# A change to a kernel

A Trainium2 kernel in Tile. Each change is traced through the code before it is run; then its result is given, and at the end why.

## The inputs

From the reference program:

~~~python
D_MODEL = 1024
BATCH = 1
SEQ = 1024
DEPTH = 1
CHUNK = 64
Q_BLOCK = 128
GDN_HEADS = D_MODEL // 256
GDN_DK = 128
GDN_DV = 128
GDN_WIDTH = GDN_HEADS * GDN_DV
FOX_HEADS = D_MODEL // 128
FOX_DH = 64
FOX_WIDTH = FOX_HEADS * FOX_DH
CONV_W = 4
D_FF = 4 * D_MODEL
D_PLE = 256
LN_EPS = 1e-5
NORM_EPS = 1e-6
ALPHA = (2.0 * DEPTH) ** 0.25
BETA_INIT = (8.0 * DEPTH) ** -0.25
GDN_QK = GDN_HEADS * GDN_DK
GDN_QKV = 2 * GDN_QK + GDN_WIDTH
OFF_Z = GDN_QKV
OFF_BETA = OFF_Z + GDN_WIDTH
OFF_A = OFF_BETA + GDN_HEADS
OFF_FOX = OFF_A + GDN_HEADS
OFF_F = OFF_FOX + 3 * FOX_WIDTH
D_IN = OFF_F + FOX_HEADS
kernel_name = 'hybrid_gdn_fox_deepnorm_block'
_first_inputs = setup_inputs
_narrow_inputs = setup_inputs
~~~

The reference program's inputs, by name, type and shape:

~~~text
x: float32 [1, 1024, 1024]
p: float32 [1, 1, 1024, 256]
ln_in_g: float32 [1024]
ln_in_b: float32 [1024]
w_in: float32 [1, 1024, 3600]
conv_w: float32 [1, 4, 1536]
a_log: float32 [1, 4]
dt_bias: float32 [1, 4]
gdn_norm_g: float32 [1, 128]
b_f: float32 [1, 8]
fox_norm_g: float32 [1, 64]
w_out: float32 [1, 1024, 1024]
ln1_g: float32 [1, 1024]
ln1_b: float32 [1, 1024]
w_up: float32 [1, 1024, 4096]
w_down: float32 [1, 4096, 1024]
w_ple: float32 [1, 256, 1024]
w_ple_gate: float32 [1, 1024, 1024]
b_ple_gate: float32 [1, 1024]
ln2_g: float32 [1, 1024]
ln2_b: float32 [1, 1024]
~~~

## The kernel

This version passes the check below. Parts that the changes do not touch are left out, as marked.

~~~python
from contextlib import ExitStack
import concourse.bass as bass
import concourse.tile as tile
from concourse import mybir
from concourse.masks import make_identity
from concourse._compat import with_exitstack
F32 = mybir.dt.float32
F32R = mybir.dt.float32r
BF16 = mybir.dt.bfloat16
I32 = mybir.dt.int32
AF = mybir.ActivationFunctionType
ALU = mybir.AluOpType
P = 128
T = 1024
D = 1024
NT = T // P
NK = D // P
GH = 4
FH = 8
DH = 64
# ... lines 21 to 24 left out
LN_EPS = 1e-5
NORM_EPS = 1e-6
BIG = 1.0e30
def _sl(i, n=P):
    return slice(i * n, (i + 1) * n)
@with_exitstack
def tile_block(ctx: ExitStack, tc: tile.TileContext, x, p, ln_in_g, ln_in_b, w_in, conv_w, a_log, dt_bias,
# ... lines 32 to 34 left out
    PS = bass.MemoryType.PSUM
    x, p, out = x[0], p[0, 0], out[0]
    w_in, conv_w, a_log, dt_bias = w_in[0], conv_w[0], a_log[0], dt_bias[0]
    w_out, w_up, w_down, w_ple, w_ple_gate = w_out[0], w_up[0], w_down[0], w_ple[0], w_ple_gate[0]
    def tt(eng, o, a, b, op):
        eng.tensor_tensor(out=o, in0=a, in1=b, op=op)
    def stt(o, a, s, b, op0, op1):
        nc.vector.scalar_tensor_tensor(out=o, in0=a, scalar=s, in1=b, op0=op0, op1=op1)
    def split_lo(eng, lo, src, hi):
        eng.tensor_tensor(out=lo, in0=src, in1=hi.bitcast(F32), op=ALU.subtract)
    cpool = ctx.enter_context(tc.tile_pool(name="const", bufs=1))
    spool = ctx.enter_context(tc.tile_pool(name="small", bufs=2))
    ast = ExitStack()
    apool = ast.enter_context(tc.tile_pool(name="act", bufs=1, reuse_waits="tile"))
    def rsqrt(y, v):
        n = v.shape[-1]
        a = spool.tile([P, 64], F32, tag="nwt", name="nwt")[:, :n]
        nc.vector.tensor_scalar(out=y.bitcast(I32), in0=v.bitcast(I32), scalar1=1, scalar2=None,
                                op0=ALU.logical_shift_right)
        nc.vector.tensor_scalar(out=y.bitcast(I32), in0=y.bitcast(I32), scalar1=-1.0,
                                scalar2=float(0x5F3759DF), op0=ALU.mult, op1=ALU.add)
        if n == 1:
            nc.vector.tensor_scalar(out=a, in0=v, scalar1=-0.5, scalar2=None, op0=ALU.mult)
            b = spool.tile([P, 1], F32, tag="nwb", name="nwb")
            for _ in range(3):
                stt(b, y, y, a, ALU.mult, ALU.mult)
                stt(y, b, 1.5, y, ALU.add, ALU.mult)
            return
        for _ in range(3):
            tt(nc.vector, a, y, y, ALU.mult)
            stt(a, a, -0.5, v, ALU.mult, ALU.mult)
            stt(y, a, 1.5, y, ALU.add, ALU.mult)
# ... lines 67 to 80 left out
        act_hi.append(apool.tile([P, 4, NK, P], F32R, tag=f"act_hi{n}", name=f"act_hi{n}"))
        act_lo.append(apool.tile([P, 4, NK, P], F32R, tag=f"act_lo{n}", name=f"act_lo{n}"))
# ... lines 83 to 107 left out
    wst = ExitStack()
    wpool = wst.enter_context(tc.tile_pool(name="wstream", bufs=2, reuse_waits="tile"))
    def ln_stats(xt, i=None, st=None):
        if st is None:
            st = spool.tile([P, 2, 6], F32, tag="st", name="st")
        for i in range(2) if i is None else (i,):
            nc.vector.bn_stats(out=st[:, i, :], in_=xt[:, _sl(i, 512)])
        return st
    def ln_rows(xt, g_b, b_b, o, how="dve", st=None):
        st = ln_stats(xt) if st is None else st
        mv = spool.tile([P, 2], F32, tag="mv", name="mv")
        nc.vector.bn_aggr(out=mv, in_=st)
        ve = spool.tile([P, 2], F32, tag="ve", name="ve")
        nc.vector.tensor_scalar(out=ve[:, 0:1], in0=mv[:, 1:2], scalar1=LN_EPS, scalar2=None, op0=ALU.add)
        rsqrt(ve[:, 1:2], ve[:, 0:1])
        if how == "dve":
            stt(o, xt, mv[:, 0:1], g_b, ALU.subtract, ALU.mult)
            for i in range(2):
                cs = _sl(i, 512)
                stt(o[:, cs], o[:, cs], ve[:, 1:2], b_b[:, cs], ALU.mult, ALU.add)
        else:
            stt(ve[:, 0:1], mv[:, 0:1], -1.0, ve[:, 1:2], ALU.mult, ALU.mult)
            nc.scalar.activation(out=o, in_=xt, func=AF.Identity, scale=ve[:, 1:2], bias=ve[:, 0:1])
            tt(nc.vector if how == "spread" else nc.gpsimd, o, o, g_b, ALU.mult)
            tt(nc.gpsimd, o, o, b_b, ALU.add)
    def to_act(src, t):
        for half in range(2):
# ... lines 135 to 137 left out
            hi = act_hi[t // 4][:, t % 4, half * 4:half * 4 + 4]
            nc.scalar.copy(out=hi, in_=ps)
            split_lo(nc.vector, act_lo[t // 4][:, t % 4, half * 4:half * 4 + 4], ps, hi)
    pdst = ExitStack()
    psd = pdst.enter_context(tc.tile_pool(name="psd", bufs=3, space=PS))
    pxs = ExitStack()
    psx = pxs.enter_context(tc.tile_pool(name="psa", bufs=5, space=PS, reuse_waits="tile"))
    def pj(name):
        return psd.tile([P, 512], F32, tag="pj", name=name)
    def sm(name):
        return psx.tile([P, 512], F32, tag="sm", name=name)
    def load_w(src, name):
        raw = wpool.tile([P, NK, P], F32, tag="w_raw", name=name + "_raw")
        nc.sync.dma_start(out=raw, in_=src.rearrange("(k q) c -> q k c", q=P))
        wh = wpool.tile([P, NK, P], F32R, tag="w_hi", name=name + "_hi")
        wl = wpool.tile([P, NK, P], F32R, tag="w_lo", name=name + "_lo")
        nc.scalar.copy(out=wh, in_=raw)
        split_lo(nc.gpsimd, wl, raw, wh)
        return wh, wl
    def w_split(src, name, eng):
        raw = wpool.tile([P, NK, P], F32, tag="w_raw", name=name + "_raw").rearrange("q a b -> q (a b)")
        nc.sync.dma_start(out=raw, in_=src)
        wh = wpool.tile([P, NK, P], F32R, tag="w_hi", name=name + "_hi").rearrange("q a b -> q (a b)")
        wl = wpool.tile([P, NK, P], F32R, tag="w_lo", name=name + "_lo").rearrange("q a b -> q (a b)")
        nc.scalar.copy(out=wh, in_=raw)
# ... lines 163 to 176 left out
    with tc.tile_pool(name="start", bufs=2, reuse_waits="tile") as stp:
# ... lines 178 to 205 left out
        def load_wv(k0):
            for k in range(k0, k0 + 4):
                raw = stp.tile([P, 520], F32, tag="wv_raw", name=f"wvr{k}", bufs=4)
# ... lines 209 to 217 left out
        def ple_prep(half):
            for k in range(2):
# ... lines 220 to 222 left out
                hi = pth[:, k, _sl(half, 512)]
# ... lines 224 to 270 left out
        ps = sm("ps_cols")
# ... lines 272 to 276 left out
    def col_stage(kp):
# ... lines 278 to 313 left out
        ps = sm("ps_cum")
        nc.tensor.matmul(ps[:, 0:96], upper, lgf, start=True, stop=True)
        nc.tensor.matmul(ps[:, 128:224], ones, lgf, start=True, stop=True)
        rows = kp.tile([P, P], F32, tag="rows", name="rows", bufs=1)
# ... lines 318 to 329 left out
        rv = rows[:, 32:96].rearrange("q (h t) -> q h t", t=8)
# ... lines 331 to 333 left out
        rt = kp.tile([P, P], F32, tag="rt", name="rt", bufs=1)
        nc.vector.tensor_copy(out=rt, in_=ps2[:, 0:P])
        nc.sync.dma_start(out=row_spill, in_=rt)
    with tc.tile_pool(name="colst", bufs=1, side="right") as kp:
        col_stage(kp)
    pxs.close()
    cst = ExitStack()
    cp = cst.enter_context(tc.tile_pool(name="conv", bufs=2, reuse_waits="tile"))
    def conv_silu(col, ti):
        edge = spool.tile([P, 3], F32, tag="edge", name="edge")
        for n, ps in proj_ch(col, f"g{ti}"):
            o = cp.tile([P, 512], F32, tag="cv", name="cv", bufs=3)
# ... lines 346 to 353 left out
            th = cp.tile([P, 512], F32, tag="th", name="th", bufs=3)
# ... lines 355 to 361 left out
    def fox_proj(pr):
        for w in range(2):
            for n, ps in proj_ch(2056 + w * 512 + pr * P, f"f{'qk'[w]}{pr}"):
                st = cp.tile([P, 512], F32, tag="cv", name="fst", bufs=3)
# ... lines 366 to 371 left out
        for n, ps in proj_ch(1536 + h * P, f"gz{h}"):
            sz = cp.tile([P, 512], F32, tag="cv", name="sz", bufs=3)
# ... lines 374 to 379 left out
    gst = ExitStack()
    gp = gst.enter_context(tc.tile_pool(name="gdn", bufs=2, reuse_waits="tile"))
    gr = gst.enter_context(tc.tile_pool(name="gdnr", bufs=2, side="right", reuse_waits="tile"))
    psx = pxs.enter_context(tc.tile_pool(name="psg", bufs=5, space=PS, reuse_waits="tile"))
# ... lines 384 to 391 left out
    def gdn_a(hp):
# ... lines 393 to 398 left out
        for h in hs:
            c = H[h]
            c["ka"] = gr.tile([P, 3, 8, P], F32, tag="ka", name=f"ka{h}", bufs=2)
# ... lines 402 to 421 left out
                        nc.tensor.transpose(ps[:, i], c["ka"][:, w, half * 4 + i], ident)
# ... lines 423 to 427 left out
        rr = gr.tile([P, 32], F32, tag="rr", name=f"rr{hp}")
# ... lines 429 to 444 left out
                    nc.tensor.matmul(ps[:, i], c["ka"][:, 0, ch], c["ka"][:, 0:2, ch], start=True, stop=True)
# ... lines 446 to 484 left out
    def gdn_b(hp):
        hs = (2 * hp, 2 * hp + 1)
        for lvl in range(2):
            for half in range(2):
# ... lines 489 to 498 left out
                for h in hs:
                    c, pm = H[h], pms[h]
                    tm, ttm = c["tm"], c["ttm"]
                    if lvl == 0:
                        ps1 = sm("ps_tp").rearrange("q (c i) -> q c i", i=P)
                        for i in range(4):
                            nc.tensor.matmul(ps1[:, i], ttm[:, half * 4 + i], pm[:, i], start=True, stop=True)
                    ps2 = sm("ps_ttp").rearrange("q (c i) -> q c i", i=P)
                    for i in range(4):
                        nc.tensor.matmul(ps2[:, i], pm[:, i], ttm[:, half * 4 + i], start=True, stop=True)
                    if lvl == 0:
                        tt(nc.vector, tm[:, cs], tm[:, cs], ps1, ALU.subtract)
                    tt(nc.vector, ttm[:, cs], ttm[:, cs], ps2, ALU.subtract)
    def gdn_chain(hp):
# ... lines 513 to 516 left out
        for ch in range(8):
            if ch:
                for h in hs:
                    c = H[h]
                    ps = sm("ps_ks")
                    nc.tensor.matmul(ps[:, 0:P], c["ka"][:, 0, ch], S[h], start=True, stop=True)
                    stt(c["vb"][:, ch], ps[:, 0:P], neg[:, h * 8 + ch:h * 8 + ch + 1], c["vb"][:, ch], ALU.mult, ALU.add)
            for h in hs:
                c = H[h]
                ps = sm("ps_vn")
# ... lines 527 to 529 left out
            if ch:
                for h in hs:
                    pss[h] = sm("ps_o")
                    nc.tensor.matmul(pss[h][:, 0:P], H[h]["qd"][:, ch], S[h], start=True, stop=False)
            if ch < 7:
                for h in hs:
                    c = H[h]
                    ps = sm("ps_s")
# ... lines 538 to 540 left out
                    else:
                        stt(S[h], S[h], egl[:, h * 8 + ch:h * 8 + ch + 1], ps[:, 0:P], ALU.mult, ALU.add)
            for h in hs:
                c = H[h]
                ps = sm("ps_o") if ch == 0 else pss[h]
                nc.tensor.matmul(ps[:, 0:P], c["ka"][:, 2, ch], vn[h], start=(ch == 0), stop=True)
                nc.scalar.activation(out=c["vb"][:, ch], in_=ps[:, 0:P], func=AF.Copy, scale=c["rq"][:, ch:ch + 1])
# ... lines 548 to 557 left out
        rsqrt(ro, ssf)
        for j, h in enumerate(hs):
            vb = H[h]["vb"]
            for half in range(2):
                cs = slice(half * 4, half * 4 + 4)
                tt(nc.vector if half else nc.gpsimd, vb[:, cs], vb[:, cs],
                   ro[:, 8 * j + half * 4:8 * j + half * 4 + 4].unsqueeze(2).to_broadcast([P, 4, P]), ALU.mult)
# ... lines 565 to 584 left out
    gst.close()
    pxs.close()
    fst = ExitStack()
    fp = fst.enter_context(tc.tile_pool(name="fox", bufs=2, reuse_waits="tile"))
    fh = [fst.enter_context(tc.tile_pool(name=f"foxh{j}", bufs=1, reuse_waits="tile")) for j in range(2)]
    fvp = fst.enter_context(tc.tile_pool(name="foxv", bufs=2, reuse_waits="tile"))
    frs = ExitStack()
    fr = frs.enter_context(tc.tile_pool(name="foxr", bufs=2, side="right", reuse_waits="tile"))
    psf = pxs.enter_context(tc.tile_pool(name="psf", bufs=2, space=PS, reuse_waits="tile"))
    def fox_load(h):
        pr, j = h // 2, h % 2
        raw = [fp.tile([P, T], F32, tag="qk_raw", name=f"qkr{h}_{w}", bufs=2) for w in range(2)]
        for w in range(2):
            for half in range(2):
                nc.sync.dma_start(out=raw[w][_sl(half, 64)], in_=qk_spill[w, pr, _sl(j, 64), :])
        qa = fh[j].tile([P, T], F32R, tag="qa", name=f"qa{h}")
        ka = fh[j].tile([P, T], F32R, tag="ka", name=f"ka{h}")
        kl = fh[j].tile([P, T], F32R, tag="kl", name=f"kl{h}")
        nc.scalar.copy(out=qa, in_=raw[0])
        split_lo(nc.vector, qa[64:128], raw[0][64:128], qa[64:128])
        nc.gpsimd.tensor_copy(out=ka, in_=raw[1])
        split_lo(nc.gpsimd, kl, raw[1], ka)
        cb = fh[j].tile([P, T], F32, tag="cb", name=f"cb{h}")
        nc.sync.dma_start(out=cb, in_=row_spill[32 + h * 8:40 + h * 8, :].rearrange("c i -> (c i)").partition_broadcast(P))
        return qa, ka, kl, cb
    def fox_values(pr):
        raw = fp.tile([P, 8, 2, DH], F32, tag="qk_raw", name=f"vr{pr}", bufs=2)
        nc.sync.dma_start(out=raw.rearrange("q t a d -> q t (a d)"),
                          in_=v_spill[:, _sl(pr)].rearrange("(t q) c -> q t c", q=P))
        va = []
        for j in range(2):
            va.append(fvp.tile([P, 8, 2, DH], F32R, tag="va", name=f"va{pr}_{j}", bufs=3))
            nc.scalar.copy(out=va[j][:, :, 0], in_=raw[:, :, j])
            split_lo(nc.gpsimd, va[j][:, :, 1], raw[:, :, j], va[j][:, :, 0])
        return va
    heads, pairs, tiles = {}, {}, {}
    def fox_a(h, r):
        j = h % 2
        qa, ka, kl, cb = heads[h]
        W = (r + 1) * P
        s = tiles[h, r] = fr.tile([P, T], F32, tag="s", name="s", bufs=2)
        m = fr.tile([P, 2], F32, tag="m", name="m", bufs=4)
        cut = min(W, 512) if W != 640 else 384
        for i, (n0, n1) in enumerate([(0, max(cut, 256)), (cut, W)][:1 + (W > 512)]):
            e = min(W, n1)
            diag = n0 <= r * P < n1
            ps = psf.tile([P, 512], F32, tag="sc", name="ps_sc")
            nc.tensor.matmul(ps[:, :n1 - n0], qa[:, _sl(r)], ka[:, n0:n1], start=True, stop=False)
            nc.tensor.matmul(ps[:, :n1 - n0], qa[:, _sl(r)], kl[:, n0:n1], start=False, stop=not diag)
            if diag:
                nc.tensor.matmul(ps[:, r * P - n0:(r + 1) * P - n0], identb, mask_f, start=False, stop=True)
            nc.vector.tensor_tensor_reduce(out=s[:, n0:e], in0=ps[:, :e - n0], in1=cb[:, n0:e], scale=1.0,
                                           scalar=3.0e38 if i == 0 else m[:, 0:1],
                                           op0=ALU.add, op1=ALU.min, accum_out=m[:, i:i + 1])
        nc.scalar.activation(out=s[:, :W], in_=s[:, :W], func=AF.Exp, bias=m[:, i:i + 1], scale=-1.0,
                             accum_out=pairs[h // 2][2][:, r, j:j + 1])
    def fox_b(h, r):
        g, rr = r // 2, r % 2
        nk = 2 * g + 2
        s = tiles.pop((h, r))
        if rr == 0:
            kmax = 4 if g < 2 else 8
            pool = fvp if kmax == 4 else fr
            pth = pool.tile([P, kmax, 2, P], F32R, tag=f"pt_hi{kmax}", name=f"pth{h}_{g}", bufs=1)
            ptl = pool.tile([P, kmax, 2, P], F32R, tag=f"pt_lo{kmax}", name=f"ptl{h}_{g}", bufs=1)
# ... lines 650 to 653 left out
        for k0 in range(0, r + 1, 4):
            kn = min(4, r + 1 - k0)
            pt = psf.tile([P, 512], F32, tag="pt", name="ps_pt").rearrange("q (c i) -> q c i", i=P)
            for i in range(kn):
                nc.tensor.transpose(pt[:, i], s[:, _sl(k0 + i)], ident)
            hi = pth[:, k0:k0 + kn, rr]
            nc.scalar.copy(out=hi, in_=pt[:, :kn])
            split_lo(nc.vector, ptl[:, k0:k0 + kn, rr], pt[:, :kn], hi)
    def fox_c(h, g):
        j = h % 2
        nk = 2 * g + 2
        va, osb, _ = pairs[h // 2]
        pth, ptl = tiles.pop((h, "c", g))
        po = psf.tile([P, 512], F32, tag="av", name="ps_av", bufs=1)
        for kb in range(nk):
            for i, pt in enumerate((pth, ptl)):
                nc.tensor.matmul(po[:, 0:256], va[j][:, kb].rearrange("q a d -> q (a d)"),
# ... lines 671 to 673 left out
        nc.scalar.copy(out=ot, in_=po[:, 0:256])
# ... lines 675 to 679 left out
    def fox_pair(pr):
        _, osb, ls = pairs[pr]
# ... lines 682 to 693 left out
        rsqrt(fn, ss)
        tt(nc.vector, fn, fn, lsf, ALU.mult)
        tt(nc.gpsimd, o16, o16, fn.unsqueeze(2).to_broadcast([P, 16, DH]), ALU.mult)
    def fox_out(pr):
        osb = pairs[pr][1]
        for half in range(2):
# ... lines 700 to 703 left out
            hi = act_hi[half][:, :, 4 + pr]
            nc.scalar.activation(out=hi, in_=ps, func=AF.Copy, scale=fox_g)
            stt(act_lo[half][:, :, 4 + pr], ps, fox_g, hi.bitcast(F32), ALU.mult, ALU.subtract)
# ... lines 707 to 711 left out
    def gdn_mix(h):
        o = fp.tile([P, 8, P], F32, tag="qk_raw", name=f"o{h}", bufs=2)
        nc.sync.dma_start(out=o.rearrange("q c i -> q (c i)"), in_=o_spill[h])
        for half in range(2):
            s = cp.tile([P, 512], F32, tag="cv", name="szl", bufs=3)
# ... lines 717 to 720 left out
            stt(s, ps, gdn_gh, s, ALU.mult, ALU.mult)
            hi = act_hi[half][:, :, h]
            s = s.rearrange("q (t i) -> q t i", i=P)
            nc.scalar.copy(out=hi, in_=s)
            split_lo(nc.gpsimd, act_lo[half][:, :, h], s, hi)
# ... lines 726 to 731 left out
    for i in range(n + 12):
# ... lines 733 to 738 left out
                gdn_mix((h - 6) * 2 + r // 4)
        if 1 <= i <= n:
            h, r = steps[i - 1]
            fox_b(h, r)
            if r % 2:
                tiles[h, "c", r // 2] = tiles.pop((h, "p"))
        if 2 <= i < n + 2:
            h, r = steps[i - 2]
            if r % 2:
                fox_c(h, r // 2)
                if r == 7 and h % 2:
                    fox_pair(h // 2)
                    later[max(i + 8, n - 14 + 4 * (h // 2))] = h // 2
        if i in later:
            fox_out(later[i])
    frs.close()
    pxs.close()
    h1_spill = tc.dram_tile([T, D], F32, name="h1_spill")
    acc_spill = tc.dram_tile([T, D], F32, name="acc_spill")
# ... lines 758 to 769 stand in the diff
    def w_tiles(name):
        places = [(wpool, t, 2) for t in ("w_hi", "w_lo") * 2]
        places += [(fh[0], t, 1) for t in ("qa", "ka", "kl", "cb")]
        places += [(fp, "qk_raw", 2)] * 2 + [(fh[1], t, 1) for t in ("qa", "ka", "kl", "cb")] + [(fvp, "va", 3)] * 2
        keys = [(n, k2, part) for n in range(2) for k2 in range(4) for part in range(2)]
        return {key: pool.tile([P, 2, 512], F32R, tag=tag, name=f"{name}_{i}", bufs=bufs)
                for i, (key, (pool, tag, bufs)) in enumerate(zip(keys, places))}
    def load_half(w, n, tiles, name):
        out = []
        for k2 in range(NK // 2):
            raw = wpool.tile([P, NK, P], F32, tag="w_raw", name=name + "_raw").rearrange("q a b -> q (a b)")
            raw = raw.rearrange("q (k c) -> q k c", c=512)
            nc.sync.dma_start(out=raw, in_=w[_sl(k2, 256), _sl(n, 512)].rearrange("(k q) c -> q k c", q=P))
            hi, lo = tiles[n, k2, 0], tiles[n, k2, 1]
            nc.scalar.copy(out=hi, in_=raw)
            split_lo(nc.gpsimd, lo, raw, hi)
            out += [(hi[:, i], lo[:, i]) for i in range(2)]
        return out
    def tok_mm(ps, t, ws):
        for k in range(NK):
# ... lines 790 to 802 stand in the diff
    g1 = fvp.tile([P, D], F32, tag="pt_hi4", name="g1", bufs=1)
# ... lines 804 to 809 stand in the diff
        j = t % 4
        if t >= 4:
            b11 = cp.tile([P, 512], F32, tag="cv", name="b11", bufs=3)
            nc.sync.dma_start(out=b11, in_=h1_spill[_sl(j), 0:512])
        for n in range(2):
# ... lines 815 to 928 stand in the diff
            stt(vj, vj, 1.0, pl, ALU.add, ALU.mult)
            nc.scalar.mul(out=hb, in_=hb, mul=ALPHA)
# ... lines 931 to 960 stand in the diff
        prod(h, "P3", pb)
# ... lines 962 to 1008 stand in the diff
            stt(v, v, 0.0, v, ALU.max, ALU.mult)
# ... lines 1010 to 1029 stand in the diff
    with tc.high_priority(offset=2 * LOOK):
        load_up(0)
    for c in range(NP):
# ... lines 1033 to 1050 stand in the diff
            return
# ... lines 1052 to 1063 stand in the diff
    R = {}
# ... lines 1065 to 1074 stand in the diff
            g = i * NP + c
            if c % 2 == 0:
                load_wd()
# ... lines 1078 to 1085 stand in the diff
                                     stop=(c == NP - 1 and wi == 2), skip_group_check=chain)
            if more:
                more(c)
# ... lines 1089 to 1101 stand in the diff
        tt(nc.gpsimd, W["B12", c], W["B12", c], W["B11", c], ALU.subtract)
        tt(nc.gpsimd, W["B22", c], W["B22", c], W["B12", c], ALU.subtract)
    done = [0]
    def t12_next(c):
        while ("B12", done[0]) in W and done[0] < NP and (done[0] // 2 < loaded[0] - 25 or c == NP - 1):
            t12(done[0])
            done[0] += 1
    def t34(c):
        tt(nc.gpsimd, W["B11", c], W["B22", c], W["B11", c], ALU.subtract)
        tt(nc.gpsimd, W["B21", c], W["B21", c], W["B22", c], ALU.subtract)
# ... lines 1112 to 1127 stand in the diff
        load_r(1)
        load_wd()
        load_r(2)
    down(0, b, False, "B22")
    down(1, a, False, "B11", with_acc)
    add(a, 0, 0)
    down(2, b, False, "B21", t12_next)
    add(b, 0, 0)
    down(3, a, True, "B22", t34)
    add(a, 0, 1)
    down(4, b, False, "B12")
# ... lines 1139 to 1146 stand in the diff
    add(a, 1, 0)
    for t in range(4):
        finish(t, "shared")
    for js in ((0, 1), (2,), (3,)):
# ... lines 1151 to 1160 stand in the diff
                        nc.tensor.matmul(b[j], rs[x][:, i, _sl(j - js[0])], Q[c0 + i][y],
                                         start=(c0 == 0 and i == 0 and wi == 0),
# ... lines 1163 to 1173 stand in the diff
def kernel(**inputs):
    import numpy as np
    import concourse.bacc as bacc
    from concourse.bass_utils import run_bass_kernel_spmd
    nc = bacc.Bacc("TRN2", target_bir_lowering=False, num_devices=1)
    arrays, args = {}, []
    for name in _INS:
        a = np.ascontiguousarray(inputs[name])
        arrays[f"in_{name}_dram"] = a
        args.append(nc.dram_tensor(f"in_{name}_dram", a.shape, mybir.dt.from_np(a.dtype), kind="ExternalInput").ap())
    for i, (shape, dtype) in enumerate(_OUTS):
        args.append(nc.dram_tensor(f"out_{i}_dram", shape, mybir.dt.from_np(np.dtype(dtype)), kind="ExternalOutput").ap())
    with tile.TileContext(nc) as tc:
        tile_block(tc, *args)
    r = run_bass_kernel_spmd(nc, [arrays], core_ids=[0])
    return r.results[0]["out_0_dram"]
~~~

## The check

Each version is built for the chip and then run in the instruction-level simulator with its race detector on. The run must end, and the outputs must be finite and agree with the reference within bounds. A version can fail by a data race, a semaphore race, a deadlock, NaN or inf, wrong values, a read of memory that it has not written, or a refusal by the build. The simulator fills memory that was never written with NaN and refuses most reads of bytes that still belong to an earlier tile. Tile gives a tile its slot at its first write; tiles of one tag take their slots in the order in which the code first writes them, while other ready work may be reordered; a deadlock over slots is found when the kernel is built.

## Change 1, to the kernel above

~~~diff
--- before.py
+++ after.py
@@ -758,12 +758,20 @@
     t2_spill = tc.dram_tile([512, 512], F32, name="t2_spill")
     sst = ExitStack()
     sbp = sst.enter_context(tc.tile_pool(name="sb", bufs=1, side="right", reuse_waits="tile"))
-    B = {}
-    def block(pool, name, tag=None):
-        b = pool.tile([P, 2, 4, 512], F32R, tag=tag or name, name=name)
-        B[name] = b[:, 0], b[:, 1]
-    block(sbp, "B11")
-    block(sbp, "B21")
+    B, BT = {}, {}
+    def block(name, *parts):
+        if len(parts) == 1:
+            (pool, tag), = parts
+            b = pool.tile([P, 2, 4, 512], F32R, tag=tag, name=name, bufs=1)
+            BT[name] = [(0, 4, b[:, 0], b[:, 1])]
+        elif len(parts) == 2:
+            BT[name] = [(0, 4, *(pool.tile([P, 4, 512], F32R, tag=tag, name=name, bufs=1) for pool, tag in parts))]
+        else:
+            b = [pool.tile([P, 2, 512], F32R, tag=tag, name=name, bufs=bufs) for pool, tag, bufs in parts]
+            BT[name] = [(0, 2, b[0], b[2]), (2, 4, b[1], b[3])]
+        B[name] = [[t[2 + i][:, k - t[0]] for t in BT[name] for k in range(t[0], t[1])] for i in range(2)]
+    block("B11", (sbp, "B11h"), (sbp, "B11l"))
+    block("B21", (sbp, "B21"))
     hst = ExitStack()
     hpool = hst.enter_context(tc.tile_pool(name="hrows", bufs=2, side="right", reuse_waits="tile"))
     psx = pxs.enter_context(tc.tile_pool(name="pso", bufs=5, space=PS, reuse_waits="tile"))
@@ -790,13 +798,13 @@
             for wi, (a, w) in enumerate(((act_hi, ws[k][0]), (act_hi, ws[k][1]), (act_lo, ws[k][0]))):
                 nc.tensor.matmul(ps, a[t // 4][:, t % 4, k], w, start=(k == 0 and wi == 0),
                                  stop=(k == NK - 1 and wi == 2))
-    def to_block(pool, name, j, row):
-        ps = pool.tile([P, 512], F32, tag="sm", name="ps_tr").rearrange("q (k i) -> q k i", i=P)
+    def to_block(bank, name, j, row):
+        ps = bank("ps_tr").rearrange("q (k i) -> q k i", i=P)
         for k in range(4):
             nc.tensor.transpose(ps[:, k], row[:, _sl(k)], ident)
-        hi, lo = (b[:, :, _sl(j)] for b in B[name])
-        nc.scalar.copy(out=hi, in_=ps)
-        split_lo(nc.vector, lo, ps, hi)
+        for k0, k1, hi, lo in BT[name]:
+            nc.scalar.copy(out=hi[:, :, _sl(j)], in_=ps[:, k0:k1])
+            split_lo(nc.vector, lo[:, :, _sl(j)], ps[:, k0:k1], hi[:, :, _sl(j)])
     wot = w_tiles("wo")
     with tc.high_priority(offset=LOOK):
         wo = [load_half(w_out, n, wot, f"wo{n}") for n in range(2)]
@@ -804,6 +812,10 @@
     b1 = fvp.tile([P, D], F32, tag="pt_lo4", name="b1", bufs=1)
     nc.scalar.dma_start(out=g1, in_=ln1_g[0].partition_broadcast(P))
     nc.scalar.dma_start(out=b1, in_=ln1_b[0].partition_broadcast(P))
+    rows = {}
+    def mix_blocks(t):
+        for name, row in rows.pop(t, ()):
+            to_block(sm, name, t % 4, row)
     for t in range(NT):
         h1 = hpool.tile([P, D], F32, tag="h1", name=f"h1_{t}")
         nc.sync.dma_start(out=h1, in_=h_spill[_sl(t), :])
@@ -815,114 +827,91 @@
             ps = pj("ps_mix")
             tok_mm(ps, t, wo[n])
             stt(h1[:, _sl(n, 512)], h1[:, _sl(n, 512)], ALPHA, ps, ALU.mult, ALU.add)
+        mix_blocks(t - 1)
         ln_rows(h1, g1, b1, h1)
         nc.sync.dma_start(out=h1_spill[_sl(t), :], in_=h1)
         if t < 4:
-            to_block(psx, "B11", j, h1[:, 0:512])
-            to_block(psx, "B21", j, h1[:, 512:D])
+            rows[t] = ("B11", h1[:, 0:512]), ("B21", h1[:, 512:D])
             continue
         if t == 4:
-            block(apool, "T2", "act_hi0")
-            block(apool, "T1", "act_lo0")
+            block("T2", (apool, "act_hi0"))
+            block("T1", (apool, "act_lo0"))
         t1 = cp.tile([P, 512], F32, tag="th", name="t1", bufs=3)
         t2 = cp.tile([P, 512], F32, tag="th", name="t2", bufs=3)
         tt(nc.gpsimd, t1, h1[:, 0:512], b11, ALU.subtract)
         tt(nc.gpsimd, t2, h1[:, 512:D], t1, ALU.subtract)
         nc.sync.dma_start(out=t2_spill[_sl(j), :], in_=t2)
-        to_block(psx, "T2", j, t2)
-        to_block(psx, "T1", j, t1)
-    hst.close()
-    fst.close()
-    cst.close()
-    wst.close()
-    pxs.close()
-    pdst.close()
+        rows[t] = ("T2", t2), ("T1", t1)
     PAIR = {"P1": ("A11", "B11"), "P2": ("A12", "B21"), "P6": ("S2", "T2"), "P5": ("S1", "T1"), "P7": ("S3", "T3"),
             "P3": ("S4", "B22"), "P4": ("A22", "T4")}
-    block(apool, "T3", "act_hi1")
-    block(apool, "B22", "act_lo1")
-    stp = sst.enter_context(tc.tile_pool(name="st", bufs=1, side="right", reuse_waits="tile"))
-    block(stp, "T4")
+    block("T3", (apool, "act_hi1"))
+    block("B22", (apool, "act_lo1"))
+    block("T4", (hpool, "h1", 2), (hpool, "h1", 2), (fh[1], "qa", 1), (fh[1], "ka", 1))
+    SLOT = {"raw": (wpool, "w_raw", 2), "hi": (wpool, "w_hi", 2), "lo": (wpool, "w_lo", 2), "qk": (fp, "qk_raw", 2),
+            "va": (fvp, "va", 3), "ph": (fvp, "pt_hi4", 1), "pl": (fvp, "pt_lo4", 1)}
+    SLOT.update({f"{tag}{j}": (fh[j], tag, 1) for j in range(2) for tag in ("qa", "ka", "kl", "cb")})
+    def slot(key, shape, name, dt=F32):
+        pool, tag, bufs = SLOT[key]
+        return pool.tile(shape, dt, tag=tag, name=name, bufs=bufs)
     def combos(eng, a, s):
         tt(eng, s["S3"], a["A11"], a["A21"], ALU.subtract)
         tt(eng, s["S1"], a["A21"], a["A22"], ALU.add)
         tt(eng, s["S2"], a["A22"], s["S3"], ALU.subtract)
         tt(eng, s["S4"], a["A12"], s["S2"], ALU.subtract)
-    class Places:
-        def __init__(self, pool, tags):
-            self.pool, self.tags = pool, {tag: (shape, dt, bufs) for tag, shape, dt, bufs in tags}
-            self.first = {tag: self.new(tag, tag) for tag in self.tags}
-        def new(self, tag, name):
-            shape, dt, bufs = self.tags[tag]
-            return self.pool.tile(shape, dt, tag=tag, name=name, bufs=bufs)
-        def __call__(self, tag, name=None):
-            return self.first.pop(tag) if tag in self.first else self.new(tag, name or tag)
-    gst = ExitStack()
-    gps = gst.enter_context(tc.tile_pool(name="gps", bufs=1, space=PS, reuse_waits="tile"))
-    gq = gst.enter_context(tc.tile_pool(name="gate", bufs=1, reuse_waits="tile"))
     wb = [P, 4, 256]
+    GA = [{}, {}]
+    GSLOT = {("A11", 0): "raw", ("A12", 0): "raw", ("A21", 0): "kl0", ("A22", 0): "cb0",
+             ("A11", 1): "qa0", ("A12", 1): "ka0", ("A21", 1): "va", ("A22", 1): "va"}
+    def load_g(nm, h):
+        k, n = int(nm[2]) - 1, int(nm[1]) - 1
+        a = GA[h][nm] = slot(GSLOT[nm, h], wb, f"g{nm}_{h}")
+        nc.sync.dma_start(out=a, in_=w_ple_gate[k * 512:k * 512 + 512, n * 512 + h * 256:n * 512 + h * 256 + 256]
+                          .rearrange("(k q) c -> q k c", q=P))
     with tc.high_priority(offset=LOOK):
-        G = Places(gq, [("A11_0", wb, F32, 1), ("A12_0", wb, F32, 1), ("ghi", wb, F32R, 2), ("glo", wb, F32R, 2),
-                        ("A21_0", wb, F32, 1), ("A22_0", wb, F32, 1), ("gS2", wb, F32, 1),
-                        ("r0", [P, D], F32, 2), ("rb", [P, 512], F32, 2), ("rt", [P, 512], F32, 2),
-                        ("A11_1", wb, F32, 1), ("A12_1", wb, F32, 1), ("A21_1", wb, F32, 1), ("A22_1", wb, F32, 1),
-                        ("bg", [P, D], F32, 1), ("gv", wb, F32, 2), ("pl", [P, 2, 256], F32, 2),
-                        ("hb", [P, 2, 256], F32, 2)])
-        GP = Places(gps, [("sm", [P, 512], F32, 2), ("a0", wb, F32, 1), ("a1", wb, F32, 1), ("b", wb, F32, 1)])
-        GA = [{}, {}]
-        def load_g(nm, h):
-            k, n = int(nm[2]) - 1, int(nm[1]) - 1
-            a = GA[h][nm] = G(f"{nm}_{h}")
-            nc.sync.dma_start(out=a, in_=w_ple_gate[k * 512:k * 512 + 512, n * 512 + h * 256:n * 512 + h * 256 + 256]
-                              .rearrange("(k q) c -> q k c", q=P))
-        bg = G("bg")
         for h in range(2):
             load_g("A11", h)
             load_g("A12", h)
             if h == 0:
                 load_g("A21", 0)
                 load_g("A22", 0)
-                nc.scalar.dma_start(out=bg, in_=b_ple_gate[0].partition_broadcast(P))
         load_g("A21", 1)
         load_g("A22", 1)
-    gps2 = GP
-    class Rot:
-        @staticmethod
-        def tile(shape, dt, tag, name):
-            return GP("sm", name)
+        bg = slot("va", [P, D], "bg")
+        nc.scalar.dma_start(out=bg, in_=b_ple_gate[0].partition_broadcast(P))
     def gate_mm(ps, a, b, first):
         for j in range(4):
             for k in range(4):
                 for wi, (s, w) in enumerate(((0, 0), (0, 1), (1, 0))):
-                    nc.tensor.matmul(ps[:, j], B[b][s][:, k, _sl(j)], a[w][:, k],
+                    nc.tensor.matmul(ps[j // 2][:, j % 2], B[b][s][k][:, _sl(j)], a[w][:, k],
                                      start=(first and j % 2 == 0 and k == 0 and wi == 0),
                                      stop=(j % 2 == 1 and k == 3 and wi == 2), skip_group_check=True)
     gs = [{}, {}]
     def prod(h, p, ps=None):
         s, t = PAIR[p]
         src = GA[h][s]
-        hi, lo = G("ghi", f"g{s}h"), G("glo", f"g{s}l")
+        hi, lo = slot("hi", wb, f"g{s}h", F32R), slot("lo", wb, f"g{s}l", F32R)
         nc.scalar.copy(out=hi, in_=src)
         split_lo(nc.vector, lo, src, hi)
         first = ps is None
         if first:
-            ps = GP(f"a{h}" if p == "P1" else "b", f"ps_g{p}")
+            ps = [bank(f"ps_g{p}").rearrange("q (j c) -> q j c", c=256) for bank in ((sm, sm) if p == "P1" else (sm, pj))]
         gate_mm(ps, (hi, lo), t, first)
         return ps
-    def bias(n, h):
-        return bg[:, n * 512 + h * 256:n * 512 + h * 256 + 256].unsqueeze(1).to_broadcast(wb)
-    def vals(p, n, h):
-        v = G("gv")
-        tt(nc.vector, v, p, bias(n, h), ALU.add)
+    def vals(key, p, n, h):
+        v = slot(key, wb, "gv")
+        bias = bg[:, n * 512 + h * 256:n * 512 + h * 256 + 256].unsqueeze(1).to_broadcast([P, 2, 256])
+        for jj in range(2):
+            tt(nc.vector, v[:, 2 * jj:2 * jj + 2], p[jj], bias, ALU.add)
         return v
     def plus(v, p):
-        tt(nc.vector, v, v, p, ALU.add)
+        for jj in range(2):
+            tt(nc.vector, v[:, 2 * jj:2 * jj + 2], v[:, 2 * jj:2 * jj + 2], p[jj], ALU.add)
     def gout(v, n, h, t0):
         cs = slice(n * 512 + h * 256, n * 512 + h * 256 + 256)
         nc.scalar.activation(out=v, in_=v, func=AF.Tanh, scale=0.5)
         for jj in range(2):
             rows = slice(t0 * 512 + jj * 256, t0 * 512 + jj * 256 + 256)
-            pl, hb = G("pl"), G("hb")
+            pl, hb = (cp.tile([P, 2, 256], F32, tag=tag, name=name, bufs=3) for tag, name in (("cv", "pl"), ("th", "hb")))
             nc.sync.dma_start(out=pl, in_=ple_spill[rows, cs].rearrange("(j q) c -> q j c", q=P))
             nc.sync.dma_start(out=hb, in_=h1_spill[rows, cs].rearrange("(j q) c -> q j c", q=P))
             vj = v[:, 2 * jj:2 * jj + 2]
@@ -931,30 +920,31 @@
             tt(nc.gpsimd, vj, vj, hb, ALU.add)
             nc.sync.dma_start(out=acc_spill[rows, cs].rearrange("(j q) c -> q j c", q=P), in_=vj)
     def rest(j):
-        r0, rb, rt = G("r0"), G("rb"), G("rt")
+        r0, r2 = slot("qk", [P, D], "r0"), slot("cb1", [P, 2, 512], "r2")
+        rb, rt = r2[:, 0], r2[:, 1]
         nc.sync.dma_start(out=r0, in_=h1_spill[_sl(j), :])
         nc.sync.dma_start(out=rb, in_=h1_spill[_sl(4 + j), 512:D])
         nc.sync.dma_start(out=rt, in_=t2_spill[_sl(j), :])
         tt(nc.gpsimd, r0[:, 0:512], rt, r0[:, 0:512], ALU.subtract)
         tt(nc.gpsimd, r0[:, 512:D], r0[:, 512:D], rt, ALU.subtract)
-        to_block(Rot, "T3", j, r0[:, 0:512])
-        to_block(Rot, "B22", j, rb)
-        to_block(Rot, "T4", j, r0[:, 512:D])
+        to_block(pj, "T3", j, r0[:, 0:512])
+        to_block(pj, "B22", j, rb)
+        to_block(pj, "T4", j, r0[:, 512:D])
     def gate_start(h):
         gs[h]["a"] = prod(h, "P1")
-        x = vals(gs[h]["a"], 0, h)
+        x = vals("pl" if h else "ph", gs[h]["a"], 0, h)
         plus(x, prod(h, "P2"))
         gout(x, 0, h, 0)
         a = GA[h]
         a["S3"], a["S1"], a["S4"] = a["A11"], a["A21"], a["A12"]
     def gate_end(h):
         ps, a = gs[h]["a"], GA[h]
-        a["S2"] = G("gS2", f"gS2_{h}")
+        a["S2"] = slot("kl1", wb, f"gS2_{h}")
         combos(nc.vector, dict(a), a)
         prod(h, "P6", ps)
-        y = vals(ps, 0, h)
+        y = vals("ph", ps, 0, h)
         pb = prod(h, "P5")
-        z = vals(pb, 1, h)
+        z = vals("pl", pb, 1, h)
         prod(h, "P7", ps)
         plus(z, ps)
         gout(z, 1, h, 1)
@@ -962,47 +952,49 @@
         plus(y, pb)
         gout(y, 0, h, 1)
         prod(h, "P4", ps)
-        gout(vals(ps, 1, h), 1, h, 0)
+        gout(vals("pl", ps, 1, h), 1, h, 0)
     gate_start(0)
+    mix_blocks(7)
     gate_start(1)
     for j in range(4):
         rest(j)
     gate_end(0)
     gate_end(1)
-    gst.close()
     NP = DFF // 256
-    ust = ExitStack()
-    ups = ust.enter_context(tc.tile_pool(name="ups", bufs=8, space=PS, reuse_waits="tile"))
-    up = ust.enter_context(tc.tile_pool(name="up", bufs=2, reuse_waits="tile"))
     wt, row = [P, 4, P], [P, 512]
-    U = Places(up, [("uraw", [P, NK, 2, P], F32, 2), ("u11", row, F32, 2), ("u12", row, F32, 2), ("uhi", wt, F32R, 5),
-                    ("ulo", wt, F32R, 5)] + [("w" + s, wt, F32, 1) for s in ("S3", "S1", "S2", "S4")] +
-               [("u22", row, F32, 2), ("u21", row, F32, 2)] + [("d" + s, row, F32, 2) for s in ("S3", "S1", "S2", "S4")])
+    HL = ("kl0", "cb0", "qk", "qk", "cb1")
+    hl = [0]
     r_spill = {(nm, c): tc.dram_tile([4, P, 512], F32, name=f"r{nm}_{c}")
                for c in range(NP // 4) for nm in ("A11", "A12", "A22", "S3", "S1", "S2", "S4")}
     uraw = {}
     def load_up(c):
-        uraw[c] = U("uraw", f"uraw{c}")
-        nc.sync.dma_start(out=uraw[c], in_=w_up[:, _sl(c, 256)].rearrange("(k q) (f c) -> q k f c", q=P, c=P))
+        uraw[c] = []
+        for f in range(2):
+            v = slot("raw" if c % 2 == 0 else ("qa0", "ka0")[f], [P, NK, P], f"uraw{c}_{f}")
+            nc.sync.dma_start(out=v, in_=w_up[:, (2 * c + f) * P:(2 * c + f + 1) * P].rearrange("(k q) c -> q k c", q=P))
+            uraw[c].append(v)
     def mlp_up(c):
         raw = uraw.pop(c)
-        a = {"A11": raw[:, 0:4, 0], "A12": raw[:, 4:8, 0], "A21": raw[:, 0:4, 1], "A22": raw[:, 4:8, 1]}
-        for nm in ("S3", "S1", "S2", "S4"):
-            a[nm] = U("w" + nm)
+        a = {f"A{f + 1}{k + 1}": raw[f][:, 4 * k:4 * k + 4] for f in range(2) for k in range(2)}
+        s31, s24 = slot("kl1", [P, 2, 4, P], "wS31"), slot("va", [P, 2, 4, P], "wS24")
+        a.update({"S3": s31[:, 0], "S1": s31[:, 1], "S2": s24[:, 0], "S4": s24[:, 1]})
+        ua, ub = (slot(key, [P, 2, 512], name) for key, name in (("hi", "ua"), ("lo", "ub")))
+        da, db = (slot("va", [P, 2, 512], name) for name in ("da", "db"))
         ps = {}
         def prod(p, chain=None):
             s, t = PAIR[p]
-            hi, lo = U("uhi", f"u{s}h"), U("ulo", f"u{s}l")
+            v = slot(HL[hl[0] % 5], [P, 2, 4, P], f"u{s}", F32R)
+            hl[0] += 1
+            hi, lo = v[:, 0], v[:, 1]
             nc.scalar.copy(out=hi, in_=a[s])
             split_lo(nc.vector, lo, a[s], hi)
-            ps[p] = ps[chain] if chain else ups.tile([P, 512], F32, tag="up", name=f"ps_u{p}")
+            ps[p] = ps[chain] if chain else (pj if p == "P2" else sm)(f"ps_u{p}")
             for k in range(4):
                 for wi, (w, b) in enumerate(((hi, 0), (hi, 1), (lo, 0))):
-                    nc.tensor.matmul(ps[p], w[:, k], B[t][b][:, k], start=(chain is None and k == 0 and wi == 0),
+                    nc.tensor.matmul(ps[p], w[:, k], B[t][b][k], start=(chain is None and k == 0 and wi == 0),
                                      stop=(k == 3 and wi == 2), skip_group_check=chain is not None)
             return ps[p]
-        def keep(tag, p):
-            v = U(tag)
+        def keep(v, p):
             nc.scalar.copy(out=v, in_=p)
             return v
         def act(v):
@@ -1010,20 +1002,19 @@
         p1 = prod("P1")
         p2 = prod("P2")
         combos(nc.vector, a, a)
-        u11 = keep("u11", p1)
+        u11 = keep(ua[:, 0], p1)
         tt(nc.vector, u11, u11, p2, ALU.add)
         act(u11)
-        u12 = keep("u12", prod("P6", "P1"))
-        u22 = keep("u22", prod("P5"))
+        u12 = keep(ua[:, 1], prod("P6", "P1"))
+        u22 = keep(ub[:, 0], prod("P5"))
         tt(nc.vector, u22, u22, prod("P7", "P1"), ALU.add)
         act(u22)
         tt(nc.vector, u12, u12, prod("P3", "P5"), ALU.add)
         act(u12)
-        u21 = keep("u21", prod("P4", "P1"))
+        u21 = keep(ub[:, 1], prod("P4", "P1"))
         act(u21)
         d = {"A11": u11, "A12": u21, "A21": u12, "A22": u22}
-        for nm in ("S3", "S1", "S2", "S4"):
-            d[nm] = U("d" + nm)
+        d.update({"S3": da[:, 0], "S1": da[:, 1], "S2": db[:, 0], "S4": db[:, 1]})
         combos(nc.gpsimd, d, d)
         for nm in ("A11", "A12", "A22", "S3", "S1", "S2", "S4"):
             nc.sync.dma_start(out=r_spill[nm, c // 4][c % 4], in_=d[nm])
@@ -1033,18 +1024,23 @@
         if c + 1 < NP:
             load_up(c + 1)
         mlp_up(c)
-    ust.close()
-    ast.close()
-    sst.close()
-    dps = ctx.enter_context(tc.tile_pool(name="dps", bufs=1, space=PS, reuse_waits="tile"))
-    dq = ctx.enter_context(tc.tile_pool(name="dq", bufs=4, side="right", reuse_waits="tile"))
-    wd = ctx.enter_context(tc.tile_pool(name="wd", bufs=1, reuse_waits="tile"))
-    acp = ctx.enter_context(tc.tile_pool(name="accp", bufs=1, reuse_waits="tile"))
-    W = {}
+    W, W2 = {}, {}
     ORDER = ("P3", "P1", "P2", "P6", "P5", "P7")
     WORDER = ("B22", "B11", "B21", "B12")
     w_down_v = w_down.rearrange("(c f q) n -> f q c n", f=2, q=P)
     loaded = [0]
+    PL = {"B22": ["ph", "pl"] + [("act_hi0", i) for i in range(4)] + [("act_lo0", i) for i in (0, 1)],
+          "B11": [(f"act_{x}1", i) for x in ("hi", "lo") for i in range(4)],
+          "B21": ["va", "va", "va", "kl0", "cb0", "kl1", "qk", "qk"],
+          "B12": [("act_lo0", 2), ("act_lo0", 3), "cb1", "qa0", "ka0", "raw", "raw", "qa1"]}
+    ACC = ("lo", "lo", "hi", "hi", "ka1")
+    big = {}
+    def wd_tile(key, name, dt=F32):
+        if isinstance(key, str):
+            return slot(key, [P, 2, 512], name, dt)
+        if (key[0], dt) not in big:
+            big[key[0], dt] = apool.tile([P, 4, 2, 512], dt, tag=key[0], name=name, bufs=1)
+        return big[key[0], dt][:, key[1]]
     def load_wd():
         i = loaded[0]
         if i >= 32:
@@ -1052,12 +1048,19 @@
         loaded[0] += 1
         nm, c = WORDER[i // 8], 2 * (i % 8)
         f, n = int(nm[1]) - 1, int(nm[2]) - 1
-        w2 = wd.tile([P, 2, 512], F32, tag=f"{nm}_{c // 2}", name=f"{nm}_{c}")
+        w2 = wd_tile(PL[nm][c // 2], f"{nm}_{c}")
+        W2[nm, c] = w2
         W[nm, c], W[nm, c + 1] = w2[:, 0], w2[:, 1]
         nc.sync.dma_start(out=w2, in_=w_down_v[f, :, c:c + 2, _sl(n, 512)])
-    def split_r(tag, src, eng):
-        hi, lo = (dq.tile(row, F32R, tag=tag + s, name=tag + s) for s in "hl")
-        hi, lo = (v.rearrange("q (a b) -> q a b", b=src.shape[-1]) if len(src.shape) == 3 else v for v in (hi, lo))
+    x0 = sbp.tile([P, 4, 512], F32, tag="B11h", name="rr", bufs=1)
+    x1 = sbp.tile([P, 4, 512], F32R, tag="B11l", name="rh", bufs=1)
+    x2 = sbp.tile([P, 2, 4, 512], F32R, tag="B21", name="rl", bufs=1)
+    x3 = [hpool.tile([P, 2, 512], F32R, tag="h1", name="ql", bufs=2) for _ in range(2)]
+    count = {"r": 0, "q": 0}
+    def split_d(which, src, eng):
+        i = count[which] % 4
+        count[which] += 1
+        hi, lo = (x1[:, i], x2[:, 0, i]) if which == "r" else (x2[:, 1, i], x3[i // 2][:, i % 2])
         nc.scalar.copy(out=hi, in_=src)
         split_lo(eng, lo, src, hi)
         return hi, lo
@@ -1065,10 +1068,10 @@
     def load_r(g):
         if g < len(ORDER) * NP:
             p, c = ORDER[g // NP], g % NP
-            R[g] = dq.tile(row, F32, tag="rr", name="rr")
+            R[g] = x0[:, g % 4]
             nc.sync.dma_start(out=R[g], in_=r_spill[PAIR[p][0], c // 4][c % 4])
-    banks = [[dps.tile(row, F32, tag=f"{s}{j}", name=f"ps_d{s}") for j in range(4)] for s in "ba"]
-    b, a = banks
+    b = [bank("ps_db") for bank in (pj, pj, pj, sm)]
+    a = [sm("ps_da") for _ in range(4)]
     AHEAD = 3
     def down(i, ps, chain, nm, more=None):
         for c in range(NP):
@@ -1078,8 +1081,8 @@
                 if c // 2 % 3 == 2 - i % 3:
                     load_wd()
             load_r(g + AHEAD)
-            rs = split_r("r", R.pop(g), nc.vector)
-            qs = split_r("q", W[nm, c], nc.vector)
+            rs = split_d("r", R.pop(g), nc.vector)
+            qs = split_d("q", W[nm, c], nc.vector)
             for wi, (x, y) in enumerate(((0, 0), (0, 1), (1, 0))):
                 for j in range(4):
                     nc.tensor.matmul(ps[j], rs[x][:, _sl(j)], qs[y], start=(not chain and c == 0 and wi == 0),
@@ -1089,13 +1092,18 @@
     acc = {}
     def add(ps, t0, n):
         for j in range(4):
-            v = acc[t0 * 4 + j][:, _sl(n, 512)]
+            v = acc[t0 * 4 + j][n]
             tt(nc.vector, v, v, ps[j], ALU.add)
     def with_acc(c):
         if c % 2 == 0:
             t = c // 2
-            acc[t] = acp.tile([P, D], F32, name=f"acc{t}")
-            nc.sync.dma_start(out=acc[t], in_=acc_spill[_sl(t), :])
+            if t < 5:
+                v = slot(ACC[t], [P, 2, 512], f"acc{t}")
+                acc[t] = [v[:, n] for n in range(2)]
+            else:
+                acc[t] = [cp.tile(row, F32, tag=("cv", "th")[n], name=f"acc{t}_{n}", bufs=3) for n in range(2)]
+            for n in range(2):
+                nc.sync.dma_start(out=acc[t][n], in_=acc_spill[_sl(t), _sl(n, 512)])
         if c == 10:
             add(b, 0, 1)
     def t12(c):
@@ -1112,16 +1120,34 @@
     Q = {}
     def q4(c):
         if c % 2 == 0:
-            hi = wd.tile([P, 2, 512], F32R, tag=f"B22_{c // 2}", name=f"q4h_{c}")
-            lo = wd.tile([P, 2, 512], F32R, tag=f"B12_{c // 2}", name=f"q4l_{c}")
+            q2 = [wd_tile(PL[nm][c // 2], f"q4_{c}", F32R) for nm in ("B22", "B12")]
             for i in range(2):
-                Q[c + i] = hi[:, i], lo[:, i]
+                Q[c + i] = [v[:, i] for v in q2]
         nc.scalar.copy(out=Q[c][0], in_=W["B21", c])
         split_lo(nc.gpsimd, Q[c][1], W["B21", c], Q[c][0])
     def finish(t, how, st=None):
-        ln_rows(acc[t], g2, b2, acc[t], how, st)
+        v = acc[t]
+        if st is None:
+            st = spool.tile([P, 2, 6], F32, tag="st", name="st")
+            for n in range(2):
+                nc.vector.bn_stats(out=st[:, n, :], in_=v[n])
+        mv = spool.tile([P, 2], F32, tag="mv", name="mv")
+        nc.vector.bn_aggr(out=mv, in_=st)
+        ve = spool.tile([P, 2], F32, tag="ve", name="ve")
+        nc.vector.tensor_scalar(out=ve[:, 0:1], in0=mv[:, 1:2], scalar1=LN_EPS, scalar2=None, op0=ALU.add)
+        rsqrt(ve[:, 1:2], ve[:, 0:1])
+        if how != "dve":
+            stt(ve[:, 0:1], mv[:, 0:1], -1.0, ve[:, 1:2], ALU.mult, ALU.mult)
         for n in range(2):
-            nc.sync.dma_start(out=out[_sl(t), _sl(n, 512)], in_=acc[t][:, _sl(n, 512)])
+            g, b_ = (w[:, _sl(n, 512)] for w in (g2, b2))
+            if how == "dve":
+                stt(v[n], v[n], mv[:, 0:1], g, ALU.subtract, ALU.mult)
+                stt(v[n], v[n], ve[:, 1:2], b_, ALU.mult, ALU.add)
+            else:
+                nc.scalar.activation(out=v[n], in_=v[n], func=AF.Identity, scale=ve[:, 1:2], bias=ve[:, 0:1])
+                tt(nc.gpsimd, v[n], v[n], g, ALU.mult)
+                tt(nc.gpsimd, v[n], v[n], b_, ALU.add)
+            nc.sync.dma_start(out=out[_sl(t), _sl(n, 512)], in_=v[n])
     with tc.high_priority(offset=LOOK):
         load_wd()
         load_r(0)
@@ -1139,8 +1165,7 @@
     add(b, 0, 1)
     add(b, 1, 1)
     down(5, a, True, "B11", q4)
-    g2 = wd.tile([P, D], F32, tag="B21_0", name="g2")
-    b2 = wd.tile([P, D], F32, tag="B21_1", name="b2")
+    g2, b2 = (W2["B21", c].rearrange("q a b -> q (a b)") for c in (4, 6))
     nc.scalar.dma_start(out=g2, in_=ln2_g[0].partition_broadcast(P))
     nc.scalar.dma_start(out=b2, in_=ln2_b[0].partition_broadcast(P))
     add(a, 1, 1)
@@ -1151,10 +1176,11 @@
         w = P * len(js)
         m = 512 // w
         for c0 in range(0, NP, m):
-            r = dq.tile([P, m, w], F32, tag="rr", name="rr4")
-            nc.sync.dma_start(out=r, in_=r_spill["A22", c0 // 4][c0 % 4:c0 % 4 + m, :, js[0] * P:js[0] * P + w]
+            r = x0[:, count["r"] % 4]
+            rv = r.rearrange("q (c w) -> q c w", w=w)
+            nc.sync.dma_start(out=rv, in_=r_spill["A22", c0 // 4][c0 % 4:c0 % 4 + m, :, js[0] * P:js[0] * P + w]
                               .rearrange("c q w -> q c w"))
-            rs = split_r("r", r, nc.vector)
+            rs = [v.rearrange("q (c w) -> q c w", w=w) for v in split_d("r", r, nc.vector)]
             for i in range(m):
                 for wi, (x, y) in enumerate(((0, 0), (0, 1), (1, 0))):
                     for j in js:
@@ -1163,11 +1189,19 @@
                                          stop=(c0 + i == NP - 1 and wi == 2))
         for j in js:
             t = 4 + j
-            st = ln_stats(acc[t], 1)
-            v = acc[t][:, 0:512]
-            tt(nc.vector, v, v, b[j], ALU.add)
-            ln_stats(acc[t], 0, st)
+            st = spool.tile([P, 2, 6], F32, tag="st", name="st")
+            nc.vector.bn_stats(out=st[:, 1, :], in_=acc[t][1])
+            tt(nc.vector, acc[t][0], acc[t][0], b[j], ALU.add)
+            nc.vector.bn_stats(out=st[:, 0, :], in_=acc[t][0])
             finish(t, "dve" if j == 3 else "shared", st)
+    hst.close()
+    sst.close()
+    fst.close()
+    cst.close()
+    wst.close()
+    ast.close()
+    pxs.close()
+    pdst.close()
 _INS = ['x', 'p', 'ln_in_g', 'ln_in_b', 'w_in', 'conv_w', 'a_log', 'dt_bias', 'gdn_norm_g', 'b_f', 'fox_norm_g',
         'w_out', 'ln1_g', 'ln1_b', 'w_up', 'w_down', 'w_ple', 'w_ple_gate', 'b_ple_gate', 'ln2_g', 'ln2_b']
 _OUTS = [((1, T, D), 'float32')]
~~~

### Trace

1. The hunks in order.
 - `block` now takes (pool, tag) parts: B11 is split into "B11h" and "B11l", `B` holds per-k views and `BT` pieces over a range of k.
 - `to_block` takes a bank function and loops over `BT` pieces.
 - The mix loop defers transposes through `rows`/`mix_blocks`.
 - Pool closes move to the end. T4 goes on two "h1" slots plus fh[1] "qa" and "ka". `SLOT` replaces `Places`.
 - The gate phase uses [P,512] bank pairs from `sm`/`pj`. Its SBUF tiles sit on old tags.
 - The up phase uses slots "raw", "qa0", "ka0", "kl1", "va", "hi", "lo" and the ring `HL`.
 - The down phase uses `PL`, `ACC`, `big`, and rings `x0` to `x3`. Its PSUM is pj×3 and sm×5.
 - `finish` is written out per 512 columns, `g2`/`b2` reuse `W2` tiles, and the last loop uses `x0`.

2. `block` shapes. The one-part form gives [P,2,4,512], 4096 words, equal to act tiles [P,4,NK,P] = 4·8·128 = 4096. B11's two parts are [P,4,512] each. T4's `(0, 2, b[0], b[2]), (2, 4, b[1], b[3])` gives k=2 as `b[1][:, 0]` for hi and `b[3][:, 0]` for lo. `t[2 + i][:, k - t[0]]` yields [P,512], so `B[t][b][k]` has the old width. `to_block` writes every k in 0..3 of columns `_sl(j)`, and j runs 0..3 for each block, so every byte is written.

3. Deferred rows. At t=0, `rows.pop(-1, ())` is empty. At t=1, after `tok_mm`, row 0 is transposed from h1_0 while h1_1 holds the second "h1" slot; h1_2 then takes h1_0's slot. At t=4 `mix_blocks(3)` finishes B11 and B21. T2 first writes act_hi0 in `mix_blocks(4)`; tokens 0..3 were last read by `tok_mm` at t=3. `mix_blocks(7)` stands after `gate_start(0)`, whose P1 and P2 read only B11 and B21. P6 and P5 come in `gate_end`, after it.
 Could "th" (3 slots) lock? t1_7 and t2_7 hold two slots, and `gout` in `gate_start(0)` needs `hb` twice. The first hb takes the third slot and is freed by its add; the second follows. Neither needs the transposes, so no cycle forms.

4. PSUM in the gate. `sm` resolves to the current `psx`, pool "pso" with 5 banks; `psd` has 3, total 8, the bank count the Trainium skill states. The sm order is P1_0 (2), P2_0 (1), mix (2), P1_1 (2), P2_1 (1), P5_0 (1), P5_1 (1). When P1_1 asks, a0 holds 2, and the mix tiles and P2_0 end without it. P2_1 then takes the fifth. P5_0 takes that bank after `plus` reads P2_1. pj serves single tiles and `rest` transposes, each ended by a copy and a subtract. No wait points forward.
 Flags: `ps[j // 2][:, j % 2]` with start at `j % 2 == 0` clears a bank's bits once. The j%2=1 columns find clear bits and overwrite. The Trainium skill says a `first_mm` clears the whole 2 KiB bank and that later unflagged matmuls overwrite clear columns. P6, P7 and P4 add on set bits, as the algebra needs.

5. Gate SBUF. A `wb` tile is 4·256 words = 4 KiB, matching the w_raw, qk_raw, va, pt_hi4 and foxh slots. "va" has 3 slots: A21_1, A22_1, bg, freed at the latest when the wo halves are last read at t=7. "ph" goes g1, gv(h=0), y_0, y_1; "pl" goes b1, gv(h=1), z_0, last_0, z_1, last_1, each ended by its `acc_spill` store. `combos` in place: A11←A11−A21, A21←A21+A22, S2←A22−S3, A12←A12−S2. Every source is read before it is overwritten.
 `rest` puts r0 on "qk" and rb/rt on cb1, all loaded before use. T4's h1 slots follow h1_7, whose last reads are the t1/t2 subtractions and a store.

6. Up phase. `a[f"A{f+1}{k+1}"] = raw[f][:, 4k:4k+4]`: A12 is f=0, k=1, the old `raw[:, 4:8, 0]`. The columns `(2c+f)*P` match the old `(f c)` split. Trip c=0 uses raw twice; c=1 uses qa0 and ka0 after A11_1 and A12_1 end in `gate_end(1)`; c=15 again uses qa0 and ka0.
 "va": per trip s24, da, db. s24_c takes one slot, while da_{c-1} and db_{c-1} leave after their stores; no tile waits on a later one. `HL` has 5 places for 7 products per trip, each freed by its 12 matmuls. The matmul operands `v` are F32R and written by `copy` and `split_lo`; ua and ub are F32 and only stored or combined.
 Banks: P1 and P5 on sm, P2 on pj.

7. Down-phase weights. B22 uses ph, pl, act_hi0[0..3] and act_lo0[0..1]; B11 uses act_hi1[0..3] and act_lo1[0..3]; B21 uses va×3, kl0, cb0, kl1, qk×2; B12 uses act_lo0[2..3], cb1, qa0, ka0, raw×2, qa1. `ACC` uses lo×2, hi×2 and ka1, then cv×3 and th×3. No place repeats beyond its bufs, and all were last read in the gate or up phase.
 Does a new F32R `big` tile kill live weights? `q4` runs in `down(5, ...)`. At c=0 it writes ph and act_lo0[2], taking act_lo0 from the F32 tile. That tile holds B22 c=12..15, last read by `t34` in `down(3)`, and B12 c=0..3, last read in `down(4)`. `down(5)` itself reads B11. act_hi0 likewise holds only B22. At c=12 and 14 the F32R act_lo0 gets [0] and [1], so all four parts are written before Q is read.

8. Rings. `load_r(g+3)` writes `x0[:, (g+3)%4]`, previously used by g−1, whose two split reads come earlier in code. `split_d` index i recurs after four counts; r uses x1[i] and x2[0,i], q uses x2[1,i] and x3[i//2][i%2], disjoint. For the `split_d` places the readers are TensorE and, for the hi parts, also VectorE in `split_lo`; the writers are ScalarE and VectorE. These are ordinary overlaps inside one tile, so Tile generates the semaphores. After 96 splits `count["r"]%4` is 0. The last loop loads that slot and `split_d` takes the same i, so load and split agree. For js=(0,1), w=256, m=2: 2·256=512 fits the ring row.

9. Accumulators and tail. `b` takes pj×3 and one sm; `a` takes the other four sm: 5 of 5, in first-write order since `down(0, b)` precedes `down(1, a)`. `with_acc` loads t=0..7 at c=0..14; `add(b, 0, 1)` at c=10 needs t=0..3, loaded by c=6.
 `g2`/`b2` overwrite W2 for c=4 and 6 (va, kl0). `q4` was the last reader of B21, and their tile handles are still live with no successor on va or kl0, so neither is another tile's bytes.
 `finish` gives the same two formulas per half; the statistics cover both halves before the rsqrt.

10. Space and closing. No new pool is opened: the right side holds sb at 32 KiB (8+8+16, formerly 16+16) and hrows at 8 KiB, which coexisted before. Close order is hst, sst on the right; fst, cst, wst, ast on the left; pxs, pdst in PSUM. Each is the reverse of its opening. GpSimd operands (`combos`, `split_lo` in q4, `finish`) are all SBUF.

11. Forecast: no fault found. The riskiest access is the F32R act_lo0 tile made by `q4`, shared by B22 and B12 places. It is closed by `down(4, b, False, "B12")` preceding `down(5, a, True, "B11", q4)`. The remaining doubt is slot ordering among the many shared tags at build time. The version is expected to pass.

Verdict before the run: it passes the check (chance of passing: 82 in 100).

### Result

The version passed the check. It also gave the right result on a Trainium2 chip.

## Why change 1 passed

A near version read memory that it had not written, or went out of bounds:

~~~text
RuntimeError: Attempt to read data for sbuf tensor T2_7110 (id: 865) accessed memory that's potentially conflicting with
  - act_hi0_81 (line 81, id: 11)
~~~

From that version to this one:

~~~diff
--- before.py
+++ after.py
@@ -955,4 +955,5 @@
         gout(vals("pl", ps, 1, h), 1, h, 0)
     gate_start(0)
+    mix_blocks(7)
     gate_start(1)
     for j in range(4):
~~~

Row blocks reach T2 and T1 one trip late. Trip t queues `rows[t] = ("T2", t2), ("T1", t1)`, and the transposes run only in `mix_blocks(t - 1)` of the next trip. The loop ends at t=7, so the last trip transposes row 6 and leaves row 7 queued. Only the `mix_blocks(7)` after `gate_start(0)` writes `_sl(3)`, columns 384 to 511, of T2 and T1.

The place is late enough and early enough. `gate_start(0)` and `gate_start(1)` multiply only B11 (P1) and B21 (P2), whose four rows were transposed by t=4. T2 is first read by `prod(h, "P6", ps)` and T1 by P5, both in `gate_end`, which is written after the call.

The near version differs by that one line. `T2` sits on the tag of `act_hi0`, so its untouched columns still hold the earlier tile's bytes. The message says so: a read of `T2_7110` conflicts with `act_hi0_81`. The reader is not named; it is likely the j=3 matmul of P6 in `gate_end(0)`, through `B[b][s][k][:, _sl(j)]`. T1 would meet the same gap on `act_lo0` in P5; not run. The deciding rule, that the simulator refuses most reads of bytes that still belong to an earlier tile, comes from the message and the stated check.

The trace in hindsight. Steps 2 and 3 decided it: all four j are needed, and `mix_blocks(7)` comes before P6 and P5. The last step ranked the `q4` tile riskiest; the near run shows the late row was a place that did break.

Step 5 is false in "each ended by its `acc_spill` store": g1 and b1 head those lists and end with their last reads in `ln_rows`. Step 6 is false in "only stored or combined": `ua` and `ub` parts also take additions, such as `tt(nc.vector, u11, u11, p2, ALU.add)`, and `act`. Step 4 is false in "each ended by a copy and a subtract" for the single `pj` banks of P2 and P5, whose last reads are the additions in `plus`; a T4 transpose in `rest` takes two copies and two subtracts. None of these touches the outcome.

The result settles the doubt about slot ordering among the shared tags at build time.

To carry over. When a loop's work is deferred by one trip, count the queued items after the last trip and find the call that flushes the last one before the first reader of the whole tile, above all where the tile reuses another tile's tag.
